# A change to a kernel

A Trainium2 kernel in raw Bass. Each change is traced through the code before it is run; then its result is given, and at the end why.

## The inputs

From the reference program:

~~~python
D_MODEL = 1024
BATCH = 1
SEQ = 512
DEPTH = 1
MEM_LEN = 256
A_HEADS = 4
A_QK_DIM = 64
A_V_DIM = 2 * A_QK_DIM
B_HEADS = 4
B_HEAD_DIM = 64
DILATED_PATTERNS = ((128, 1), (512, 4), (2048, 16))
DILATED_BLK = 128
C_HEADS = 4
C_HEAD_DIM = 64
IDX_HEADS = 8
IDX_DIM = 64
TOPK_MAX = 256
IN_SPLITS = (
    A_HEADS * 2 * A_QK_DIM,
    A_HEADS * 2 * A_QK_DIM,
    A_HEADS * A_V_DIM,
    B_HEADS * B_HEAD_DIM,
    B_HEADS * B_HEAD_DIM,
    B_HEADS * B_HEAD_DIM,
    C_HEADS * C_HEAD_DIM,
    C_HEADS * C_HEAD_DIM,
    C_HEADS * C_HEAD_DIM,
    IDX_HEADS * IDX_DIM,
    IDX_DIM,
    IDX_HEADS,
)
N_IN = 3656
MIX_WIDTH = A_HEADS * A_V_DIM + B_HEADS * B_HEAD_DIM + C_HEADS * C_HEAD_DIM
REL_BUCKETS = 32
REL_MAX_DIST = 2048
N_BIAS_HEADS = A_HEADS + B_HEADS + C_HEADS
MEM_HEADS = 4
MEM_HEAD_DIM = D_MODEL // MEM_HEADS
D_FF = 2816
CONV_WIDTH = 3
Q_BLK = 128
EPS = 1e-6
NEG = -1e30
DEPTH_2 = 2
RMS_EPS = 1e-6
MACARON_WEIGHT = 0.5
N_ODD = DEPTH_2 // 2
def setup_inputs(seed=0):
    out = dict(first_inputs(seed))
    for name, value in second_inputs(seed + 1).items():
        if name != "x":
            out[name + "_2"] = value
    return out
def setup_inputs(seed=0):
    import zlib
    import numpy as np
    out = dict(_drawn_inputs(seed))
    spreads = {}
    factors = {'lam_q1': 8.0,
     'norm_mem': 3.576,
     'pool_scale_2': 3.64,
     'mla_q_norm_g_2': 8.0,
     'mla_kv_norm_g_2': 8.0}
    for name, (base, spread) in spreads.items():
        noise = np.random.default_rng([zlib.crc32(name.encode()), seed]).standard_normal(out[name].shape)
        drawn = base * np.exp(spread * noise) if base else spread * noise
        out[name] = __import__('jax').numpy.asarray(drawn.astype(out[name].dtype))
    for name, factor in factors.items():
        out[name] = (out[name] * factor).astype(out[name].dtype)
    return out
~~~

## The kernel

This version passes the check below. Parts that the changes do not touch are left out, as marked.

~~~python
import math
from contextlib import ExitStack
import numpy as np
import concourse.bass as bass
from concourse import mybir
F32 = mybir.dt.float32
F32R = mybir.dt.float32r
ALU = mybir.AluOpType
ACT = mybir.ActivationFunctionType
AX_X = mybir.AxisListType.X
P = 128
D = 1024
DC = D // P
T = 512
QT = T // P
M = 256
FF = 2816
FC = FF // P
EPS = 1e-6
NEG = -1e30
HEADS = 4
LAM_INIT = 0.8 - 0.6 * math.exp(-0.3 * 0)
TAKEN = -3e38
# ... lines 24 to 36 left out
PACKS, PACK_BASE = 0, {}
# ... lines 38 to 40 left out
AHEAD = 3
# ... lines 42 to 51 left out
COLS = {}
# ... lines 53 to 59 left out
    COLS[_name] = _c
    _c += _n
N_COLS = _c
# ... lines 63 to 65 left out
N_MIXER = 30
def value(i, step, const):
    return const if i is None else i * step + const
FILT_STEPS = 5
SPEC_DVE = 3 + FILT_STEPS * QT + 1
PARTS_DVE = SPEC_DVE + 18 + 1
# ... lines 72 to 77 stand in the diff
    def __call__(self, ins):
        ins.then_inc(self.sem, 1)
# ... lines 80 to 82 left out
        self.i, self.per, self.begin = i, per, self.n
# ... lines 84 to 91 stand in the diff
        place = {"at": start}
        def put(name, shape, dt=F32):
            n = 4
            for s in shape[1:]:
                n *= s
            n = (n + 31) // 32 * 32
            t = nc.alloc_sbuf_tensor_at(name, shape, dt, offset=place["at"])
            place["at"] += n
            return t
        return put, place
    start = (nc.sbuf_base + 63) // 64 * 64
    put, fixed = region(start)
# ... lines 104 to 108 left out
    ones = put("ones", [P, P])
    rstd = put("rstd", [P, T])
    sumsq = put("sumsq", [P, T])
    scratch_at = fixed["at"]
    scratch = put("scratch", [P, 4, T])
    squares = scratch[:, 0:2, :]
    gained = scratch[:, 2:4, :]
    cols = put("cols", [P, N_COLS])
    small = put("small", [P, 96])
    lin_at = fixed["at"]
    lin_hi = put("lin_hi", [P, DC, T], F32R)
    lin_lo = put("lin_lo", [P, DC, T], F32R)
    big_at = fixed["at"]
    end = nc.sbuf_usable_end
    def col(name, n=0, rows=P):
        return cols[0:rows, COLS[name] + n:COLS[name] + n + 1]
# ... lines 125 to 131 stand in the diff
    idx_w = small[:, 24:56]
    top8 = small[:, 56:64]
    put, m1 = region(big_at)
    proj = put("proj", [P, N_MIXER, T])
    o_hi = put("o_hi", [P, DC, T], F32R)
    o_lo = put("o_lo", [P, DC, T], F32R)
    table = put("table", [P, 2, T])
# ... lines 139 to 156 stand in the diff
    biasrow = put("biasrow", [12, WIDTH])
# ... lines 158 to 161 left out
    put, m2 = region(big_at)
# ... lines 163 to 167 left out
    mem_k = put("mem_k", [P, DC, M])
    mem_v = put("mem_v", [P, 2, D])
    mem_q = put("mem_q", [P, DC, T])
    rstd_mem = put("rstd_mem", [P, M])
    o2_hi = put("o2_hi", [P, DC, T], F32R)
# ... lines 173 to 179 stand in the diff
    act_lo = put("act_lo", [P, FC, T], F32R)
# ... lines 181 to 185 left out
    put, m3c = region(m3f)
# ... lines 187 to 189 left out
    put, m4 = region(big_at)
# ... lines 191 to 212 left out
    put, m4p = region(scratch_at)
# ... lines 214 to 219 left out
    put, m4s = region(spec_at)
# ... lines 221 to 226 left out
    put, m4f = region(fsum_at)
# ... lines 228 to 232 left out
    put, m4l = region(lin_at)
# ... lines 234 to 238 left out
    put, m4o = region(spec_at)
    o4_hi = put("o4_hi", [P, DC, T], F32R)
    o4_lo = put("o4_lo", [P, DC, T], F32R)
    put, m5 = region(big_at)
# ... lines 243 to 248 left out
    head_q = put("head_q", [P, 4, T])
    head_k = put("head_k", [P, 4, T])
    pair_v = put("pair_v", [P, 2, QT, P])
    o5_hi = put("o5_hi", [P, DC, T], F32R)
# ... lines 253 to 259 stand in the diff
    bias_scratch = nc.dram_tensor("bias_scratch", (12, P, WIDTH), F32, kind="Internal").ap()
# ... lines 261 to 264 left out
    outs_done = sem("outs_done")
# ... lines 266 to 279 left out
    stored = sem("stored")
# ... lines 281 to 295 left out
    idx_added = sem("idx_added")
    idx_selected = sem("idx_selected")
    lam_dot = sem("lam_dot")
    lam_exp = sem("lam_exp")
# ... lines 300 to 305 stand in the diff
    diff_done = sem("diff_done")
# ... lines 307 to 329 left out
    up_ready = sem("up_ready")
# ... lines 331 to 340 stand in the diff
            self.turned = s("turned")
# ... lines 342 to 351 stand in the diff
    def _(sp):
        for half in range(2):
            sp.dma_start(x[:, 4 * half:4 * half + 4, :], A["x_t"][:, 4 * half:4 * half + 4, :]).then_inc(x_arrived[half], 16)
        def load(n, i):
            m = value(i, 4, n)
            if i is not None or n >= 2:
                sp.wait_ge(low_split, value(i, 4, n - 1))
            sp.dma_start(raw[:, n % 2, :], A["packs"][bass.ds(m, 1), :, :].rearrange("a p f -> p (a f)")
# ... lines 360 to 381 stand in the diff
# ... lines 382 to 415 left out
        def project_out(phase, rhs, ready, packs_each=1, total=8):
            with pe.Fori(0, 2) as i:
                for j in range(4):
                    wait_bank(phase, i, 4, j)
# ... lines 420 to 431 stand in the diff
                    source, blocks = turn_blocks(u)
                    for b in range(blocks):
                        mm = pe.transpose(ps[:, 4 + u % 2, b * P:(b + 1) * P], source[:, b * P:(b + 1) * P], ident[:, :])
# ... lines 435 to 442 stand in the diff
        project("mixer", 28, LIN, (chunk_ready, 0), s=0)
        for j in range(28, 30):
            wait_bank("mixer", None, 4, j)
# ... lines 446 to 463 left out
        for qt in range(1, QT):
            for h in range(8):
# ... lines 466 to 468 left out
# ... lines 469 to 474 stand in the diff
            if u == 0:
# ... lines 476 to 483 stand in the diff
                h = hd % 4
# ... lines 485 to 491 stand in the diff
            pe.wait_ge(att1.turned_stored, 4 * (hd + 1))
            if hd:
                pe.wait_ge(att1.head_stored, hd)
            for j in range(QT):
                if hd < 4:
                    v, target = proj[:, AV + hd, j * P:(j + 1) * P], ps[:, 6, j * P:T]
                else:
# ... lines 499 to 501 left out
# ... lines 502 to 515 stand in the diff
            mm = pe.matmul(ps[:, STAT, 0:M], ones[:, :], mem_sq[:, k, :], start=(k == 0), stop=(k == DC - 1))
# ... lines 517 to 529 left out
        pe.wait_ge(outs_done, OUT_BASE["memory_out"])
# ... lines 531 to 540 stand in the diff
            pe.wait_ge(att2.turned_stored, 4 * (h + 1))
            for c in range(2):
                if h:
                    pe.wait_ge(out_ready, 2 * h - 1 + c)
                for j in range(2):
# ... lines 546 to 559 stand in the diff
# ... lines 560 to 638 left out
        for g in range(4):
# ... lines 640 to 647 stand in the diff
            mm = pe.matmul(ps[:, 4, :], ones[:, :], scratch[:, k, :], start=(k == 0), stop=(k == 1))
        mm.then_inc(lat_sums, 1)
        pe.matmul(ps[:, 5, :], ones[:, :], scratch[:, 2, :], start=True, stop=True).then_inc(lat_sums, 1)
# ... lines 651 to 681 left out
        def latent_scores(u):
            hd, qt = u // 4, u % 4
            if u == 0:
                up_project(0)
# ... lines 686 to 694 stand in the diff
                up_project(s // 8 + 1)
        def latent_product(hd):
            pe.wait_ge(att3.turned_stored, 4 * (hd + 1))
            if hd:
                pe.wait_ge(att3.head_stored, hd)
            r = 64 * (hd % 2)
            for j in range(QT):
# ... lines 702 to 713 stand in the diff
# ... lines 714 to 803 left out
        for qt in range(1, QT):
            for h in range(8):
# ... lines 806 to 808 left out
                act.activation(relu[:, n % 2, 0:(qt + 1) * P], ps[:, 4 + n % 2, 0:(qt + 1) * P], ACT.Relu,
                               scale=0.125).then_inc(idx_relu, 1)
                n += 1
        act.wait_ge(bias_stored, 16)
        def load_table(hd):
            src = bass.AP(bias_scratch.tensor, hd * P * WIDTH + P - 1, [[WIDTH - 1, P], [1, T]])
# ... lines 815 to 843 stand in the diff
            act.wait_ge(att1.head_done, hd + 1)
            if hd < 4:
                act.activation(diff_out[:, hd, :], ps[:, 6, :], ACT.Copy).then_inc(att1.head_stored, 1)
# ... lines 847 to 869 stand in the diff
        project("memory_q", 8, 1)
        for g in range(4):
# ... lines 872 to 898 stand in the diff
            act.dma_start(buf, A[name]).then_inc(hy_arrived, 16)
        act.dma_start(absdecay[:, :], A["decay"].broadcast_to([P, 4 * T])).then_inc(hy_arrived, 16)
# ... lines 901 to 919 left out
        base, outs = PACK_BASE["pool_hyena"] + AHEAD, OUT_BASE["pool_hyena"]
# ... lines 921 to 936 left out
        for k in range(DC):
            kk = (k + 4) % 8
# ... lines 939 to 946 stand in the diff
        act.activation(scratch[:, 0:3, :], cq[:, :, :], ACT.Square).then_inc(lat_squares, 1)
        for k in range(2):
            act.wait_ge(lat_sums, k + 1)
            act.activation(cq_root[:, k, :], ps[:, 4 + k, :], ACT.Sqrt, scale=1.0 / (256, 128)[k],
                           bias=eps_c).then_inc(lat_rooted, 1)
# ... lines 952 to 968 left out
        def latent_extra(u):
            if u % 8 == 4 and u // 8 < 7:
                up_stores(u // 8 + 1)
        def latent_outs(hd):
            r = 64 * (hd % 2)
# ... lines 974 to 983 stand in the diff
            act.wait_ge(renormed, 8 + d + 1)
            act.dma_start(out[:, d, :], x[:, d, :]).then_inc(stored, 16)
    @block.vector
    def _(dve):
        order = Order(dve, dve_order)
# ... lines 989 to 1083 left out
        order(dve.scalar_tensor_tensor(out=biasrow[:, 0:512], in0=ps[0:12, 2, :], scalar=8.0, in1=maskrow[:, 0:512],
                                       op0=ALU.mult, op1=ALU.add))
# ... lines 1086 to 1090 left out
        for qt in range(1, QT):
            nk = (qt + 1) * P
# ... lines 1093 to 1163 stand in the diff
                return
            r, chunk_ = 64 * (hd % 2), 4 + (hd - 4) // 2
# ... lines 1166 to 1186 stand in the diff
        for target, first in ((mem_k, 0), (memv_f, 8)):
            with dve.Fori(0, 2) as i:
                for j in range(4):
                    dve.wait_ge(packs_used, value(i, 4, base + first + j + 1))
                    dve.tensor_tensor(target[:, bass.ds(value(i, 4, j), 1), :].rearrange("p a t -> p (a t)"), ps[:, j, 0:M],
                                      rstd_mem[:, :], ALU.mult).then_inc(outs_done, 1)
        norm(1)
        base = PACK_BASE["memory_q"]
# ... lines 1195 to 1224 stand in the diff
                dve.scalar_tensor_tensor(out=x[:, d, :], in0=x[:, d, :], scalar=col(gain, d), in1=rstd[:, :], op0=ALU.mult,
                                         op1=ALU.mult).then_inc(renormed, 1)
                if s == 3:
# ... lines 1228 to 1233 stand in the diff
            order(dve.tensor_scalar(a, ps[0:64, 4 + l % 2, :], col("filter_b", l, 64), col("filter_freq", l, 64), ALU.add, ALU.mult))
# ... lines 1235 to 1261 left out
        n, first = 0, 3 + 5 * QT
# ... lines 1263 to 1312 left out
        first = 3 + 5 * QT + 18 + 8
# ... lines 1314 to 1341 left out
        for g in range(4):
            k = 4 + g
            dve.wait_ge(out_ready, 8 + k - 1)
            dve.wait_ge(hy_pe, first + 18 + g + 1)
            dve.tensor_scalar(o4[:, k % 2, :], ps[:, g, :], col("pool_scale", g), None, ALU.mult).then_inc(mixed_ready, 1)
# ... lines 1347 to 1354 stand in the diff
            dve.wait_ge(packs_used, base + j + 1)
            dve.tensor_tensor(cq[:, j, :], ps[:, j, :], rstd[:, :], ALU.mult).then_inc(outs_done, 1)
# ... lines 1357 to 1362 left out
        for b in range(4):
            ins = dve.tensor_tensor(head_k[64:96, b, :], roped[64:96, :], scratch[64:96, 3, :], ALU.add)
            if b < 3:
                order(ins)
            else:
                ins.then_inc(rope_ready, 1)
# ... lines 1369 to 1375 stand in the diff
            dve.wait_ge(lat_high, k + 1)
            dve.tensor_tensor(cq_lo[:, k, :], cq[:, k, :], cq_hi[:, k, :].bitcast(F32), ALU.subtract).then_inc(lat_ready, 1)
# ... lines 1378 to 1392 left out
        def latent_lows(hd):
            r = 64 * (hd % 2)
            dve.wait_ge(out_high, 24 + hd + 1)
            dve.tensor_tensor(o5_lo[r:r + 64, hd // 2, :], ps[r:r + 64, 6, :], o5_hi[r:r + 64, hd // 2, :].bitcast(F32),
# ... lines 1397 to 1407 stand in the diff
# ... lines 1408 to 1460 left out
    mixer = np.concatenate([
        w_in[:, 0:1024], w_in[:, 1536:2048], w_in[:, 2304:2816], w_in[:, 3072:iq_end], ik, ik, iw, none[:, 0:120],
        w_in[:, 1024:1536], w_in[:, 2048:2304], w_in[:, 2816:3072], none, none], 1)
# ... lines 1464 to 1466 left out
        at = (layer, which)
# ... lines 1468 to 1507 left out
    feeds, A = {}, {}
    for name, a in arrays.items():
        feeds[f"in_{name}"] = np.ascontiguousarray(a)
        A[name] = nc.dram_tensor(f"in_{name}", a.shape, mybir.dt.from_np(a.dtype), kind="ExternalInput").ap()
# ... lines 1512 to 1516 left out
~~~

## The check

Each version is built for the chip and then run in the instruction-level simulator with its race detector on. The run must end, and the outputs must be finite and agree with the reference within bounds. A version can fail by a data race, a semaphore race, a deadlock, NaN or inf, wrong values, a read of memory that it has not written, or a refusal by the build. The simulator fills memory that was never written with NaN and refuses most reads of bytes that still belong to an earlier tile. The race detector takes semaphore waits and drains, with what follows from them, as order. Queue order serves between TensorE's matmuls and transposes, except in the row-tile case below; on another engine it does not order a compute instruction's write after an earlier compute instruction's read, whatever the distance. It also counts as data races, when nothing orders them, two engines on one PSUM bank and 32-partition quadrant, reads included; two matmuls from different row tiles of one tiling mode into one bank and quadrant; and two Pool instructions in which different Q7 cores both read or both write the same 16 partitions, the cores being counted from each operand's start partition. A wait on an engine's compute instruction covers its earlier compute instructions. Most reads of SBUF or PSUM bytes last written under another tensor's name are refused, padding included.

## Change 1, to the kernel above

~~~diff
--- before.py
+++ after.py
@@ -72,6 +72,9 @@
 CONV_DVE = PARTS_DVE
 CONV_STEPS = 2 * QT + 1
 HY_LOADS = 10
+DIFF_SUMS = 23
+DIFF_SCALED = 30
+TOP_AT = (0, 0, 2 * P, 5 * P)
 class Order:
     def __init__(self, engine, sem):
         self.engine, self.sem, self.n, self.i, self.per = engine, sem, 0, None, 0
@@ -84,8 +87,10 @@
     def end(self, times):
         assert self.n - self.begin == self.per, (self.n - self.begin, self.per)
         self.n, self.i = self.begin + times * self.per, None
-def build_program(nc, A, out):
+DUMP = []
+def build_program(nc, A, out, upto=99):
     ctx = ExitStack()
+    packs_total = {1: 32, 2: 40, 3: 72, 4: 140, 5: 208, 6: 232, 7: 368, 8: 388}.get(upto, PACKS)
     def sem(name):
         return ctx.enter_context(nc.semaphore(name))
     def region(start):
@@ -125,7 +130,6 @@
     eps_c, lam_c, neglam_c = small[:, 0:1], small[:, 1:2], small[:, 2:3]
     lamsum = small[:, 4:6]
     lamexp = small[:, 6:8]
-    rowmax = small[:, 8:12]
     negmax = small[:, 12:16]
     expsum = small[:, 16:20]
     invsum = small[:, 20:24]
@@ -139,18 +143,13 @@
     topmask = put("topmask", [P, 9 * P])
     assert m1["at"] <= end, (m1["at"], end)
     put, m1l = region(lin_at)
-    probs = put("probs", [P, 2, 2, T])
+    probs = put("probs", [P, 4, T])
     probs_t = put("probs_t", [P, 2, QT, T])
     diff_out = put("diff_out", [P, HEADS, T])
     assert m1l["at"] <= big_at
-    put, m1b = region(lin_at + 8192)
-    relu = put("relu", [P, 2, T])
-    score = put("score", [P, T])
-    work = put("work", [P, T])
-    put, m1c = region(lin_at + 8192)
-    diff_root = put("diff_root", [P, HEADS, T])
-    diff_sq = put("diff_sq", [P, HEADS, T])
-    assert m1c["at"] <= lin_at + 24576
+    relu = nc.alloc_sbuf_tensor_at("relu", [P, 2, T], F32, offset=lin_at + 8192)
+    diff_sq = nc.alloc_sbuf_tensor_at("diff_sq", [P, HEADS, T], F32, offset=big_at + N_MIXER * T * 4)
+    diff_root = nc.alloc_sbuf_tensor_at("diff_root", [P, HEADS, T], F32, offset=big_at + (N_MIXER + DC) * T * 4)
     put, m1d = region(big_at + 61440)
     onehot = put("onehot", [32, WIDTH])
     relb = put("relb", [32, 12])
@@ -173,7 +172,7 @@
     o2_lo = put("o2_lo", [P, DC, T], F32R)
     assert m2["at"] <= end, (m2["at"], end)
     put, m2l = region(lin_at)
-    mprobs = put("mprobs", [P, 2, 1, M])
+    mprobs = put("mprobs", [P, 3, M])
     mprobs_t = put("mprobs_t", [P, 2, 2, T])
     put, m3 = region(big_at)
     act_hi = put("act_hi", [P, FC, T], F32R)
@@ -253,7 +252,7 @@
     o5_lo = put("o5_lo", [P, DC, T], F32R)
     assert m5["at"] <= end, (m5["at"], end)
     put, m5l = region(lin_at)
-    lprobs = put("lprobs", [P, 2, 1, T])
+    lprobs = put("lprobs", [P, 3, T])
     lprobs_t = put("lprobs_t", [P, 2, QT, T])
     ps = ctx.enter_context(nc.psum_tensor("ps", [P, 8, T], F32))
     STAT = 7
@@ -300,6 +299,7 @@
     mixer_consts = sem("mixer_consts")
     diff_squares = sem("diff_squares")
     diff_sums = sem("diff_sums")
+    diff_sums_read = sem("diff_sums_read")
     diff_rooted = sem("diff_rooted")
     diff_scaled = sem("diff_scaled")
     diff_high = sem("diff_high")
@@ -331,10 +331,9 @@
     up_stored = sem("up_stored")
     up_roped = sem("up_roped")
     class Attend:
-        def __init__(self, name, base_o):
+        def __init__(self, name, units, per_head, maps, slots, lag):
             s = lambda what: sem(f"{name}_{what}")
             self.scores_ready = s("scores_ready")
-            self.scores_read = s("scores_read")
             self.max_ready = s("max_ready")
             self.exp_ready = s("exp_ready")
             self.probs_ready = s("probs_ready")
@@ -342,10 +341,22 @@
             self.turned_stored = s("turned_stored")
             self.head_done = s("head_done")
             self.head_stored = s("head_stored")
-            self.base_o = base_o
-    att1 = Attend("mixer", 0)
-    att2 = Attend("memory", 0)
-    att3 = Attend("latent", 0)
+            self.units, self.per_head, self.maps, self.slots, self.lag = units, per_head, maps, slots, lag
+        def before(self, u):
+            return max([0] + [v + 1 for v in range(u) if set(self.slots(v)) & set(self.slots(u))])
+        def turned_at(self, s):
+            return [u for u in range(self.units) if u + self.lag(u) == s]
+        def heads_at(self, s, later):
+            return [u // 4 for u in self.turned_at(s - later) if u % 4 == 3]
+        def steps(self, later):
+            return range(self.units + self.lag(self.units - 1) + later)
+        def exps_before(self, u):
+            return sum(self.maps(v) for v in range(u))
+    att1 = Attend("mixer", 48, 1, lambda u: 2 if u < 16 else 1,
+                  lambda u: [2 * (u % 2), 2 * (u % 2) + 1] if u < 16 else [u % 4], lambda u: 2 if u < 16 else 3)
+    att2 = Attend("memory", 16, 2, lambda u: 1, lambda u: [u % 3], lambda u: 2)
+    att3 = Attend("latent", 64, 1, lambda u: 1, lambda u: [u % 3], lambda u: 2)
+    SCORE_BANK = (0, 1, STAT)
     block = ctx.enter_context(nc.Block())
     LIN = (lin_hi, lin_lo)
     @block.sync
@@ -360,22 +371,23 @@
                          if i is not None else A["packs"][n]).then_inc(raw_arrived[n % 2], 16)
         for n in range(4):
             load(n, None)
-        with sp.Fori(0, PACKS // 4 - 1) as i:
+        with sp.Fori(0, packs_total // 4 - 1) as i:
             for n in range(4, 8):
                 load(n, i)
-        for n in range(PACKS, PACKS + AHEAD):
+        for n in range(packs_total, packs_total + AHEAD):
             load(n, None)
-        sp.wait_ge(stored, 16 * DC)
+        if upto == 99:
+            sp.wait_ge(stored, 16 * DC)
     @block.gpsimd
     def _(pool):
         def split_low(n, i):
             pool.wait_ge(high_split, value(i, 4, n + 1))
             pool.tensor_tensor(wlo[:, n % 4, :], raw[:, n % 2, :], whi[:, n % 4, :].bitcast(F32),
                                ALU.subtract).then_inc(low_split, 1)
-        with pool.Fori(0, PACKS // 4) as i:
+        with pool.Fori(0, packs_total // 4) as i:
             for n in range(4):
                 split_low(n, i)
-        for n in range(PACKS, PACKS + AHEAD):
+        for n in range(packs_total, packs_total + AHEAD):
             split_low(n, None)
     @block.tensor
     def _(pe):
@@ -420,12 +432,11 @@
                     for c in range(packs_each):
                         pack(phase, i, 4 * packs_each, packs_each * j + c, ps[:, j, :], rhs, chunk0=8 * c,
                              chunks=min(8, total - 8 * c), total=total, ready=ready if j == 0 else None)
-        def attend(A_, units, scores, turn_blocks, product, extra=None):
-            for s in range(units + 3):
-                if s < units:
+        def attend(A_, scores, turn_blocks, product, extra=None):
+            for s in A_.steps(2):
+                if s < A_.units:
                     scores(s)
-                if 0 <= s - 2 < units:
-                    u = s - 2
+                for u in A_.turned_at(s):
                     pe.wait_ge(A_.probs_ready, u + 1)
                     if u >= 2:
                         pe.wait_ge(A_.turned_stored, u - 1)
@@ -435,8 +446,8 @@
                     mm.then_inc(A_.turned, 1)
                 if extra:
                     extra(s)
-                if s >= 3 and (s - 3) % 4 == 3:
-                    product((s - 3) // 4)
+                for hd in A_.heads_at(s, 1):
+                    product(hd)
         pe.wait_ge(consts_arrived, 32)
         pe.wait_ge(mixer_consts, 16 * 5)
         pe.wait_ge(dve_order, 1)
@@ -469,6 +480,8 @@
                 pe.matmul(ps[:, 4 + n % 2, 0:(qt + 1) * P], proj[r:r + 64, IQ + h // 2, qt * P:(qt + 1) * P],
                           proj[r:r + 64, IK, 0:(qt + 1) * P], start=True, stop=True).then_inc(idx_logits, 1)
                 n += 1
+        if upto < 2:
+            return
         def mixer_scores(u):
             hd, qt = u // 4, u % 4
             nk = (qt + 1) * P
@@ -476,8 +489,8 @@
                 pe.wait_ge(v_stored, 8)
                 pe.wait_ge(biasrow_ready, 1)
                 pe.wait_ge(idx_added, 24)
-            if u >= 2:
-                pe.wait_ge(att1.scores_read, u - 1)
+            if att1.before(u):
+                pe.wait_ge(att1.max_ready, att1.before(u))
             if hd < 4:
                 maps = [(AQ + hd, AK + hd, 0), (AQ + hd, AK + hd, 64)]
             else:
@@ -485,7 +498,7 @@
                 q0, k0 = (BQ, BK) if hd < 8 else (CQ, CK)
                 maps = [(q0 + h // 2, k0 + h // 2, 64 * (h % 2))]
             for m, (q, k, r) in enumerate(maps):
-                mm = pe.matmul(ps[:, 2 * (u % 2) + m, 0:nk], proj[r:r + 64, q, qt * P:(qt + 1) * P],
+                mm = pe.matmul(ps[:, att1.slots(u)[m], 0:nk], proj[r:r + 64, q, qt * P:(qt + 1) * P],
                                proj[r:r + 64, k, 0:nk], start=True, stop=True)
             mm.then_inc(att1.scores_ready, 1)
         def mixer_product(hd):
@@ -502,14 +515,19 @@
                     v, target = proj[:, tile, j * P + r:j * P + r + 64], ps[r:r + 64, 6, j * P:T]
                 mm = pe.matmul(target, v, probs_t[:, hd % 2, j, j * P:T], start=(j == 0), stop=(j == QT - 1))
             mm.then_inc(att1.head_done, 1)
-        attend(att1, 48, mixer_scores, lambda u: (probs[:, u % 2, 0, :], u % 4 + 1), mixer_product)
-        for h in range(HEADS):
-            pe.wait_ge(diff_squares, h + 1)
-            pe.wait_ge(att1.scores_read, 48)
-            pe.matmul(ps[:, h, :], ones[:, :], diff_sq[:, h, :], start=True, stop=True).then_inc(diff_sums, 1)
+        def mixer_extra(s):
+            h = s - DIFF_SUMS
+            if 0 <= h < HEADS:
+                pe.wait_ge(diff_squares, h + 1)
+                if h:
+                    pe.wait_ge(diff_sums_read, h)
+                pe.matmul(ps[:, STAT, :], ones[:, :], diff_sq[:, h, :], start=True, stop=True).then_inc(diff_sums, 1)
+        attend(att1, mixer_scores, lambda u: (probs[:, att1.slots(u)[0], :], u % 4 + 1), mixer_product, extra=mixer_extra)
         pe.wait_ge(att1.head_stored, 12)
         pe.wait_ge(diff_done, HEADS)
         project_out("mixer_out", (o_hi, o_lo), None)
+        if upto < 3:
+            return
         pe.wait_ge(mem_squares, 1)
         pe.wait_ge(root_ready, 1)
         for k in range(DC):
@@ -531,10 +549,10 @@
         pe.wait_ge(memv_stored, 4)
         def memory_scores(u):
             h, qt = u // 4, u % 4
-            if u >= 2:
-                pe.wait_ge(att2.exp_ready, u - 1)
+            if att2.before(u):
+                pe.wait_ge(att2.exp_ready, att2.before(u))
             for c in range(2):
-                mm = pe.matmul(ps[:, u % 2, 0:M], mem_q[:, 2 * h + c, qt * P:(qt + 1) * P], mem_k[:, 2 * h + c, :],
+                mm = pe.matmul(ps[:, SCORE_BANK[u % 3], 0:M], mem_q[:, 2 * h + c, qt * P:(qt + 1) * P], mem_k[:, 2 * h + c, :],
                                start=(c == 0), stop=(c == 1))
             mm.then_inc(att2.scores_ready, 1)
         def memory_product(h):
@@ -546,14 +564,20 @@
                     mm = pe.matmul(ps[:, 2 + c, :], mem_v[:, j, (2 * h + c) * P:(2 * h + c + 1) * P],
                                    mprobs_t[:, h % 2, j, :], start=(j == 0), stop=(j == 1))
                 mm.then_inc(att2.head_done, 1)
-        attend(att2, 16, memory_scores, lambda u: (mprobs[:, u % 2, 0, :], 2), memory_product)
+        attend(att2, memory_scores, lambda u: (mprobs[:, u % 3, :], 2), memory_product)
         project_out("memory_out", (o2_hi, o2_lo), (out_ready, 0))
+        if upto < 4:
+            return
         def feed_forward(name, s, hidden_base):
             project(name + "_up", 2 * FC, LIN, (chunk_ready, 8 * s), s=s)
             project_out(name + "_down", (act_hi, act_lo), (hidden_low, hidden_base), packs_each=3, total=FC)
         feed_forward("conv", 2, 0)
+        if upto < 5:
+            return
         stats(3)
         feed_forward("ffn0", 4, FC)
+        if upto < 6:
+            return
         pe.wait_ge(hy_arrived, 16 * HY_LOADS)
         for l in range(3):
             if l:
@@ -640,8 +664,12 @@
             pe.matmul(ps[:, g, :], poolw[:, g, :], pooled[:, g, :], start=True, stop=True).then_inc(hy_pe, 1)
         pe.wait_ge(out_ready, 16)
         project_out("pool_hyena_out", (o4_hi, o4_lo), None)
+        if upto < 7:
+            return
         feed_forward("ffn1", 6, 2 * FC)
         feed_forward("ffn2", 7, 3 * FC)
+        if upto < 8:
+            return
         project("mla_down", 4, LIN, (chunk_ready, 64), s=8)
         pe.wait_ge(lat_squares, 1)
         for k in range(2):
@@ -686,9 +714,9 @@
             if u % 8 == 0:
                 pe.wait_ge(up_stored, 5 * (u // 8) + 5)
                 pe.wait_ge(up_roped, 2 * (u // 8) + 2)
-            if u >= 2:
-                pe.wait_ge(att3.exp_ready, u - 1)
-            pe.matmul(ps[:, u % 2, :], head_q[0:96, hd % 4, qt * P:(qt + 1) * P], head_k[0:96, hd % 4, :],
+            if att3.before(u):
+                pe.wait_ge(att3.exp_ready, att3.before(u))
+            pe.matmul(ps[:, SCORE_BANK[u % 3], :], head_q[0:96, hd % 4, qt * P:(qt + 1) * P], head_k[0:96, hd % 4, :],
                       start=True, stop=True).then_inc(att3.scores_ready, 1)
         def latent_extra(s):
             if s % 8 == 4 and s // 8 < 7:
@@ -702,12 +730,15 @@
                 mm = pe.matmul(ps[r:r + 64, 6, :], pair_v[:, (hd // 2) % 2, j, r:r + 64],
                                lprobs_t[:, hd % 2, j, :], start=(j == 0), stop=(j == QT - 1))
             mm.then_inc(att3.head_done, 1)
-        attend(att3, 64, latent_scores, lambda u: (lprobs[:, u % 2, 0, :], 4), latent_product,
+        attend(att3, latent_scores, lambda u: (lprobs[:, u % 3, :], 4), latent_product,
                extra=latent_extra)
         pe.wait_ge(att3.head_stored, MLA_HEADS)
         project_out("mla_out", (o5_hi, o5_lo), None)
+        if upto < 9:
+            return
         feed_forward("ffn3", 9, 4 * FC)
         stats(10)
+        return
     @block.scalar
     def _(act):
         order = Order(act, act_order)
@@ -815,29 +846,30 @@
             act.dma_start(table[:, hd % 2, :], src).then_inc(table_arrived[hd % 2], 16)
         load_table(0)
         load_table(1)
-        def attend(A_, units, exps, store_to, outs, extra=None):
-            for s in range(units + 4):
-                if s < units:
+        if upto < 2:
+            return
+        def attend(A_, exps, store_to, outs, extra=None):
+            for s in A_.steps(3):
+                if s < A_.units:
                     exps(s)
-                    if extra:
-                        extra(s)
-                if 0 <= s - 2 < units:
-                    u = s - 2
+                if extra:
+                    extra(s)
+                for u in A_.turned_at(s):
                     act.wait_ge(A_.turned, u + 1)
                     if u // 4 >= 2:
                         act.wait_ge(A_.head_done, (u // 4 - 1) * A_.per_head)
                     target, blocks = store_to(u)
                     act.activation(target, ps[:, 4 + u % 2, 0:blocks * P].rearrange("p (b q) -> p b q", q=P),
                                    ACT.Copy).then_inc(A_.turned_stored, 1)
-                if s >= 4 and (s - 4) % 4 == 3:
-                    outs((s - 4) // 4)
+                for hd in A_.heads_at(s, 2):
+                    outs(hd)
         def mixer_exps(u):
             hd, qt = u // 4, u % 4
-            b, nk = u % 2, (qt + 1) * P
+            nk = (qt + 1) * P
             act.wait_ge(att1.max_ready, u + 1)
-            for m in range(2 if hd < 4 else 1):
-                act.activation(probs[:, b, m, 0:nk], probs[:, b, m, 0:nk], ACT.Exp, bias=negmax[:, 2 * b + m:2 * b + m + 1],
-                               accum_out=expsum[:, 2 * b + m:2 * b + m + 1]).then_inc(att1.exp_ready, 1)
+            for b in att1.slots(u):
+                act.activation(probs[:, b, 0:nk], probs[:, b, 0:nk], ACT.Exp, scale=-1.0, bias=negmax[:, b:b + 1],
+                               accum_out=expsum[:, b:b + 1]).then_inc(att1.exp_ready, 1)
             if qt == 3 and hd + 2 < 12:
                 load_table(hd + 2)
         def mixer_outs(hd):
@@ -847,23 +879,29 @@
             else:
                 r, chunk_ = 64 * (hd % 2), 4 + (hd - 4) // 2
                 act.activation(o_hi[r:r + 64, chunk_, :], ps[r:r + 64, 6, :], ACT.Copy).then_inc(out_high, 1)
-        att1.per_head = 1
-        act.wait_ge(idx_selected, 3)
-        attend(att1, 48, mixer_exps, lambda u: (probs_t[:, (u // 4) % 2, 0:u % 4 + 1, (u % 4) * P:(u % 4 + 1) * P], u % 4 + 1),
-               mixer_outs)
-        for h in range(HEADS):
-            act.activation(diff_sq[:, h, :], diff_out[:, h, :], ACT.Square).then_inc(diff_squares, 1)
-        act.wait_ge(diff_sums, HEADS)
-        act.activation(diff_root[:, :, :], ps[:, 0:4, :], ACT.Sqrt, scale=1.0 / P, bias=eps_c).then_inc(diff_rooted, 1)
-        for h in range(HEADS):
-            act.wait_ge(diff_scaled, h + 1)
-            act.activation(o_hi[:, h, :], diff_out[:, h, :], ACT.Copy).then_inc(diff_high, 1)
+        def mixer_extra(s):
+            if s == DIFF_SUMS - 2:
+                for h in range(HEADS):
+                    act.activation(diff_sq[:, h, :], diff_out[:, h, :], ACT.Square).then_inc(diff_squares, 1)
+            if s == DIFF_SUMS + 6:
+                act.wait_ge(diff_sums_read, HEADS)
+                order(act.activation(diff_root[:, :, :], diff_root[:, :, :], ACT.Ln))
+                act.activation(diff_root[:, :, :], diff_root[:, :, :], ACT.Exp, scale=-0.5).then_inc(diff_rooted, 1)
+            h = s - DIFF_SCALED - 1
+            if 0 <= h < HEADS:
+                act.wait_ge(diff_scaled, h + 1)
+                act.activation(o_hi[:, h, :], diff_out[:, h, :], ACT.Copy).then_inc(diff_high, 1)
+        act.wait_ge(idx_added, 24)
+        attend(att1, mixer_exps, lambda u: (probs_t[:, (u // 4) % 2, 0:u % 4 + 1, (u % 4) * P:(u % 4 + 1) * P], u % 4 + 1),
+               mixer_outs, extra=mixer_extra)
         act.dma_start(mem[:, :, :], A["mem_t"]).then_inc(mem_arrived, 16)
         act.wait_ge(mem_arrived, 16)
         act.activation(mem_sq[:, :, :], mem[:, :, :], ACT.Square).then_inc(mem_squares, 1)
         act.wait_ge(mem_gained, DC)
         act.activation(mem_hi[:, :, :], mem[:, :, :], ACT.Copy).then_inc(mem_high, 1)
         residual("mixer_out", 1)
+        if upto < 3:
+            return
         act.wait_ge(mem_sums, 1)
         act.activation(rstd_mem[:, :], ps[:, STAT, 0:M], ACT.Sqrt, scale=1.0 / D, bias=eps_c).then_inc(mem_rooted, 1)
         split_only("memory_kv", 16)
@@ -872,27 +910,33 @@
             act.wait_ge(memv_turned, g + 1)
             act.activation(mem_v[:, :, 2 * g * P:2 * (g + 1) * P], ps[:, 4 + g % 2, :].rearrange("p (t c) -> p t c", t=2),
                            ACT.Copy).then_inc(memv_stored, 1)
-        def plain_exps(A_, buf, scale, n):
+        def plain_exps(A_, buf, n):
             def exps(u):
+                b = u % 3
                 act.wait_ge(A_.max_ready, u + 1)
-                if u >= 2:
-                    act.wait_ge(A_.turned, u - 1)
-                act.activation(buf[:, u % 2, 0, :], ps[:, u % 2, 0:n], ACT.Exp, scale=scale, bias=negmax[:, u % 2:u % 2 + 1],
-                               accum_out=expsum[:, u % 2:u % 2 + 1]).then_inc(A_.exp_ready, 1)
+                if A_.before(u):
+                    act.wait_ge(A_.turned, A_.before(u))
+                act.activation(buf[:, b, :], ps[:, SCORE_BANK[b], 0:n], ACT.Exp, bias=negmax[:, b:b + 1],
+                               accum_out=expsum[:, b:b + 1]).then_inc(A_.exp_ready, 1)
             return exps
         def memory_outs(h):
             for c in range(2):
                 act.wait_ge(att2.head_done, 2 * h + c + 1)
                 act.activation(o2_hi[:, 2 * h + c, :], ps[:, 2 + c, :], ACT.Copy).then_inc(out_high, 1)
-        att2.per_head = 2
-        attend(att2, 16, plain_exps(att2, mprobs, 1.0 / 16, M),
+        attend(att2, plain_exps(att2, mprobs, M),
                lambda u: (mprobs_t[:, (u // 4) % 2, :, (u % 4) * P:(u % 4 + 1) * P], 2), memory_outs)
         residual("memory_out", 2)
+        if upto < 4:
+            return
         feed_forward(0, "conv", 2, conv=True)
+        if upto < 5:
+            return
         root(3)
         for d in range(DC):
             chunk(4, d, None, (renormed, 0))
         feed_forward(1, "ffn0", 4)
+        if upto < 6:
+            return
         for part, (buf, name) in enumerate([(dcos[:, :, :], "dcos"), (dsin[:, :, :], "dsin"), (zpos[:, :], "zpos"),
                                             (fw[0:33, 0, :], "fw1"), (fw[:, 1, :], "fw2"), (fw[:, 2, :], "fw3"),
                                             (hy_wout[:, :], "fw_out"), (nyrow[:, :], "nyrow"), (poolw[:, :, :], "pool_w")]):
@@ -939,8 +983,12 @@
             act.wait_ge(mixed_ready, k + 1)
             act.activation(o4_hi[:, kk, :], o4[:, k % 2, :], ACT.Copy).then_inc(out_high, 1)
         residual("pool_hyena_out", 6)
+        if upto < 7:
+            return
         feed_forward(2, "ffn1", 6)
         feed_forward(3, "ffn2", 7)
+        if upto < 8:
+            return
         act.dma_start(rope[64:P, :], A["rope"]).then_inc(lat_arrived, 16)
         project("mla_down", 4, 8)
         act.wait_ge(outs_done, OUT_BASE["mla_down"] + 3)
@@ -974,10 +1022,11 @@
             act.wait_ge(att3.head_done, hd + 1)
             act.activation(o5_hi[r:r + 64, hd // 2, :], ps[r:r + 64, 6, :], ACT.Copy).then_inc(out_high, 1)
         up_stores(0)
-        att3.per_head = 1
-        attend(att3, 64, plain_exps(att3, lprobs, 96.0 ** -0.5, T),
+        attend(att3, plain_exps(att3, lprobs, T),
                lambda u: (lprobs_t[:, (u // 4) % 2, :, (u % 4) * P:(u % 4 + 1) * P], 4), latent_outs, extra=latent_extra)
         residual("mla_out", 9)
+        if upto < 9:
+            return
         feed_forward(4, "ffn3", 9)
         root(10)
         for d in range(DC):
@@ -1093,71 +1142,68 @@
             for h in range(8):
                 dve.wait_ge(idx_relu, n + 1)
                 w = idx_w[:, qt * 8 + h:qt * 8 + h + 1]
+                score = topmask[:, TOP_AT[qt]:TOP_AT[qt] + nk]
                 if h == 0:
-                    ins = dve.tensor_scalar(score[:, 0:nk], relu[:, n % 2, 0:nk], w, None, ALU.mult)
+                    ins = dve.tensor_scalar(score, relu[:, n % 2, 0:nk], w, None, ALU.mult)
                 else:
                     dve.wait_ge(idx_added, n)
-                    ins = dve.scalar_tensor_tensor(out=score[:, 0:nk], in0=relu[:, n % 2, 0:nk], scalar=w, in1=score[:, 0:nk],
+                    ins = dve.scalar_tensor_tensor(out=score, in0=relu[:, n % 2, 0:nk], scalar=w, in1=score,
                                                    op0=ALU.mult, op1=ALU.add)
                 ins.then_inc(idx_added, 1)
                 n += 1
             dve.wait_ge(idx_added, n)
             order(dve.tensor_tensor(score[:, qt * P:nk], score[:, qt * P:nk], diagmask[:, :], ALU.add))
-            source = score
-            for r in range(16):
-                order(dve.max(top8, source[:, 0:nk]))
-                order(dve.match_replace(out=work[:, 0:nk], in_to_replace=top8, in_values=source[:, 0:nk], imm_value=TAKEN))
-                source = work
-            at = (0, 0, 2 * P, 5 * P)[qt]
-            dve.tensor_scalar(topmask[:, at:at + nk], work[:, 0:nk], 2.0 * NEG, 8.0 * NEG, ALU.is_ge,
-                              ALU.mult).then_inc(idx_selected, 1)
-        def attend(A_, units, scoring, norming, lows, extra=None):
-            for s in range(units + 5):
-                if s < units:
+        def top_round(qt, r):
+            score = topmask[:, TOP_AT[qt]:TOP_AT[qt] + (qt + 1) * P]
+            order(dve.max(top8, score))
+            order(dve.match_replace(out=score, in_to_replace=top8, in_values=score, imm_value=TAKEN))
+            if r == 15:
+                ins = dve.tensor_scalar(score, score, 2.0 * NEG, 8.0 * NEG, ALU.is_ge, ALU.mult)
+                ins.then_inc(idx_selected, 1)
+                dve.wait_ge(idx_selected, qt)
+        if upto < 2:
+            return
+        def attend(A_, scoring, norming, lows, extra=None):
+            for s in A_.steps(4):
+                if s < A_.units:
                     scoring(s)
-                    if extra:
-                        extra(s)
-                if 0 <= s - 1 < units:
+                if 0 <= s - 1 < A_.units:
                     norming(s - 1)
-                if s >= 5 and (s - 5) % 4 == 3:
-                    lows((s - 5) // 4)
+                if extra:
+                    extra(s)
+                for hd in A_.heads_at(s, 3):
+                    lows(hd)
         def mixer_scoring(u):
             hd, qt = u // 4, u % 4
-            b, nk = u % 2, (qt + 1) * P
-            maps = 2 if hd < 4 else 1
+            slots, nk = att1.slots(u), (qt + 1) * P
             dve.wait_ge(table_arrived[hd % 2], 16 * (hd // 2 + 1))
             bias = table[:, hd % 2, T - nk:T]
             if hd >= 8 and qt:
-                at = (0, 0, 2 * P, 5 * P)[qt]
-                order(dve.tensor_tensor(scratch[:, 0, 0:nk], bias, topmask[:, at:at + nk], ALU.add))
+                order(dve.tensor_tensor(scratch[:, 0, 0:nk], bias, topmask[:, TOP_AT[qt]:TOP_AT[qt] + nk], ALU.add))
                 bias = scratch[:, 0, 0:nk]
             dve.wait_ge(att1.scores_ready, u + 1)
-            if u >= 2:
-                dve.wait_ge(att1.turned, u - 1)
-            for m in range(maps):
-                ins = dve.tensor_tensor_reduce(out=probs[:, b, m, 0:nk], in0=ps[:, 2 * b + m, 0:nk], in1=bias, scale=0.125,
-                                               scalar=-3e38, op0=ALU.add, op1=ALU.max, accum_out=rowmax[:, 2 * b + m:2 * b + m + 1])
-                if m == maps - 1:
-                    ins.then_inc(att1.scores_read, 1)
-                    dve.wait_ge(att1.scores_read, u + 1)
-                else:
-                    order(ins)
-            dve.tensor_scalar(negmax[:, 2 * b:2 * b + maps], rowmax[:, 2 * b:2 * b + maps], -1.0, None,
-                              ALU.mult).then_inc(att1.max_ready, 1)
+            if att1.before(u):
+                dve.wait_ge(att1.turned, att1.before(u))
+            for b in slots:
+                ins = dve.tensor_tensor_reduce(out=probs[:, b, 0:nk], in0=ps[:, b, 0:nk], in1=bias, scale=-0.125,
+                                               scalar=3e38, op0=ALU.add, op1=ALU.min, accum_out=negmax[:, b:b + 1])
+                if b == slots[-1]:
+                    ins.then_inc(att1.max_ready, 1)
+                    if hd >= 8 and qt:
+                        dve.wait_ge(att1.max_ready, u + 1)
         def mixer_norming(u):
-            hd, qt = u // 4, u % 4
-            b, nk = u % 2, (qt + 1) * P
-            maps = 2 if hd < 4 else 1
-            dve.wait_ge(att1.exp_ready, 2 * u + 2 if hd < 4 else 16 + u + 1)
-            order(dve.reciprocal(invsum[:, 2 * b:2 * b + maps], expsum[:, 2 * b:2 * b + maps]))
-            p0, p1 = probs[:, b, 0, 0:nk], probs[:, b, 1, 0:nk]
-            first = dve.tensor_scalar(p0, p0, invsum[:, 2 * b:2 * b + 1], None, ALU.mult)
-            if maps == 1:
+            slots, nk = att1.slots(u), (u % 4 + 1) * P
+            b = slots[0]
+            dve.wait_ge(att1.exp_ready, att1.exps_before(u + 1))
+            order(dve.reciprocal(invsum[:, b:slots[-1] + 1], expsum[:, b:slots[-1] + 1]))
+            p0 = probs[:, b, 0:nk]
+            first = dve.tensor_scalar(p0, p0, invsum[:, b:b + 1], None, ALU.mult)
+            if len(slots) == 1:
                 first.then_inc(att1.probs_ready, 1)
                 return
             order(first)
-            order(dve.tensor_tensor(invsum[:, 2 * b + 1:2 * b + 2], invsum[:, 2 * b + 1:2 * b + 2], neglam_c, ALU.mult))
-            dve.scalar_tensor_tensor(out=p0, in0=p1, scalar=invsum[:, 2 * b + 1:2 * b + 2], in1=p0, op0=ALU.mult,
+            order(dve.tensor_tensor(invsum[:, b + 1:b + 2], invsum[:, b + 1:b + 2], neglam_c, ALU.mult))
+            dve.scalar_tensor_tensor(out=p0, in0=probs[:, b + 1, 0:nk], scalar=invsum[:, b + 1:b + 2], in1=p0, op0=ALU.mult,
                                      op1=ALU.add).then_inc(att1.probs_ready, 1)
         def mixer_lows(hd):
             if hd < 4:
@@ -1166,21 +1212,33 @@
             dve.wait_ge(out_high, hd - 3)
             dve.tensor_tensor(o_lo[r:r + 64, chunk_, :], ps[r:r + 64, 6, :], o_hi[r:r + 64, chunk_, :].bitcast(F32),
                               ALU.subtract).then_inc(att1.head_stored, 1)
-        attend(att1, 48, mixer_scoring, mixer_norming, mixer_lows)
-        dve.wait_ge(diff_rooted, 1)
-        order(dve.reciprocal(diff_root[:, :, :], diff_root[:, :, :]))
-        for h in range(HEADS):
-            dve.scalar_tensor_tensor(out=diff_out[:, h, :], in0=diff_out[:, h, :], scalar=small[:, 3:4], in1=diff_root[:, h, :],
-                                     op0=ALU.mult, op1=ALU.mult).then_inc(diff_scaled, 1)
-        for h in range(HEADS):
-            dve.wait_ge(diff_high, h + 1)
-            dve.tensor_tensor(o_lo[:, h, :], diff_out[:, h, :], o_hi[:, h, :].bitcast(F32), ALU.subtract).then_inc(diff_done, 1)
+        def mixer_extra(s):
+            if s < 32:
+                for n in range(3 * s // 2, 3 * (s + 1) // 2):
+                    top_round(1 + n // 16, n % 16)
+            h = s - DIFF_SUMS - 1
+            if 0 <= h < HEADS:
+                dve.wait_ge(diff_sums, h + 1)
+                dve.tensor_scalar(diff_root[:, h, :], ps[:, STAT, :], 1.0 / P, EPS, ALU.mult, ALU.add).then_inc(diff_sums_read, 1)
+            h = s - DIFF_SCALED
+            if 0 <= h < HEADS:
+                dve.wait_ge(diff_rooted, 1)
+                dve.scalar_tensor_tensor(out=diff_out[:, h, :], in0=diff_out[:, h, :], scalar=small[:, 3:4],
+                                         in1=diff_root[:, h, :], op0=ALU.mult, op1=ALU.mult).then_inc(diff_scaled, 1)
+            h = s - DIFF_SCALED - 5
+            if 0 <= h < HEADS:
+                dve.wait_ge(diff_scaled, HEADS)
+                dve.wait_ge(diff_high, h + 1)
+                dve.tensor_tensor(o_lo[:, h, :], diff_out[:, h, :], o_hi[:, h, :].bitcast(F32), ALU.subtract).then_inc(diff_done, 1)
+        attend(att1, mixer_scoring, mixer_norming, mixer_lows, extra=mixer_extra)
         dve.wait_ge(mem_squares, 1)
         for k in range(DC):
             dve.tensor_scalar(mem[:, k, :], mem[:, k, :], col("norm_memkv", k), None, ALU.mult).then_inc(mem_gained, 1)
         dve.wait_ge(mem_high, 1)
         dve.tensor_tensor(mem_lo[:, :, :], mem[:, :, :], mem_hi[:, :, :].bitcast(F32), ALU.subtract).then_inc(mem_ready, 1)
         residual("mixer_out", 1)
+        if upto < 3:
+            return
         dve.wait_ge(mem_rooted, 1)
         order(dve.reciprocal(rstd_mem[:, :], rstd_mem[:, :]))
         base = PACK_BASE["memory_kv"]
@@ -1195,30 +1253,36 @@
         with dve.Fori(0, 2) as i:
             for j in range(4):
                 dve.wait_ge(packs_used, value(i, 4, base + j + 1))
-                dve.tensor_tensor(mem_q[:, bass.ds(value(i, 4, j), 1), :].rearrange("p a t -> p (a t)"), ps[:, j, :],
-                                  rstd[:, :], ALU.mult).then_inc(outs_done, 1)
-        def plain_scoring(A_, scale, n):
+                dve.scalar_tensor_tensor(out=mem_q[:, bass.ds(value(i, 4, j), 1), :].rearrange("p a t -> p (a t)"),
+                                         in0=ps[:, j, :], scalar=1.0 / 16, in1=rstd[:, :], op0=ALU.mult,
+                                         op1=ALU.mult).then_inc(outs_done, 1)
+        def plain_scoring(A_, n):
             def scoring(u):
+                b = u % 3
                 dve.wait_ge(A_.scores_ready, u + 1)
-                order(dve.tensor_reduce(rowmax[:, u % 2:u % 2 + 1], ps[:, u % 2, 0:n], AX_X, ALU.max))
-                dve.tensor_scalar(negmax[:, u % 2:u % 2 + 1], rowmax[:, u % 2:u % 2 + 1], -scale, None,
-                                  ALU.mult).then_inc(A_.max_ready, 1)
+                dve.tensor_reduce(negmax[:, b:b + 1], ps[:, SCORE_BANK[b], 0:n], AX_X, ALU.max,
+                                  negate=True).then_inc(A_.max_ready, 1)
             return scoring
         def plain_norming(A_, buf):
             def norming(u):
+                b = u % 3
                 dve.wait_ge(A_.exp_ready, u + 1)
-                order(dve.reciprocal(invsum[:, u % 2:u % 2 + 1], expsum[:, u % 2:u % 2 + 1]))
-                p = buf[:, u % 2, 0, :]
-                dve.tensor_scalar(p, p, invsum[:, u % 2:u % 2 + 1], None, ALU.mult).then_inc(A_.probs_ready, 1)
+                order(dve.reciprocal(invsum[:, b:b + 1], expsum[:, b:b + 1]))
+                p = buf[:, b, :]
+                dve.tensor_scalar(p, p, invsum[:, b:b + 1], None, ALU.mult).then_inc(A_.probs_ready, 1)
             return norming
         def memory_lows(h):
             for c in range(2):
                 k = 2 * h + c
                 dve.wait_ge(out_high, 8 + k + 1)
                 dve.tensor_tensor(o2_lo[:, k, :], ps[:, 2 + c, :], o2_hi[:, k, :].bitcast(F32), ALU.subtract).then_inc(out_ready, 1)
-        attend(att2, 16, plain_scoring(att2, 1.0 / 16, M), plain_norming(att2, mprobs), memory_lows)
+        attend(att2, plain_scoring(att2, M), plain_norming(att2, mprobs), memory_lows)
         residual("memory_out", 2)
+        if upto < 4:
+            return
         feed_forward(0, "conv", 2, conv=True, factor=1.0)
+        if upto < 5:
+            return
         def renorm(s, gain, count):
             norm(s)
             for d in range(DC):
@@ -1228,6 +1292,8 @@
                     chunk(4, d, None, (renormed, 0))
         renorm(3, "norm_final", 0)
         feed_forward(1, "ffn0", 4)
+        if upto < 6:
+            return
         for l in range(3):
             a, r = scratch[0:64, 0, :], scratch[0:64, 1, :]
             dve.wait_ge(hy_pe, l + 1)
@@ -1347,8 +1413,12 @@
             dve.wait_ge(out_high, 16 + k + 1)
             dve.tensor_tensor(o4_lo[:, g, :], o4[:, k % 2, :], o4_hi[:, g, :].bitcast(F32), ALU.subtract).then_inc(out_ready, 1)
         residual("pool_hyena_out", 6)
+        if upto < 7:
+            return
         feed_forward(2, "ffn1", 6)
         feed_forward(3, "ffn2", 7)
+        if upto < 8:
+            return
         norm(8)
         base = PACK_BASE["mla_down"]
         for j in range(3):
@@ -1369,7 +1439,8 @@
         for k in range(2):
             dve.wait_ge(lat_rooted, k + 1)
             order(dve.reciprocal(cq_root[:, k, :], cq_root[:, k, :]))
-        for k, gain in enumerate([col("q_norm", 0), col("q_norm", 1), col("kv_norm")]):
+        order(dve.tensor_scalar(small[:, 64:66], cols[:, COLS["q_norm"]:COLS["q_norm"] + 2], 96.0 ** -0.5, None, ALU.mult))
+        for k, gain in enumerate([small[:, 64:65], small[:, 65:66], col("kv_norm")]):
             dve.scalar_tensor_tensor(out=cq[:, k, :], in0=cq[:, k, :], scalar=gain, in1=cq_root[:, k // 2, :], op0=ALU.mult,
                                      op1=ALU.mult).then_inc(lat_normed, 1)
         for k in range(3):
@@ -1397,11 +1468,16 @@
                               ALU.subtract).then_inc(att3.head_stored, 1)
         dve.wait_ge(rope_ready, 1)
         rotations(0)
-        attend(att3, 64, plain_scoring(att3, 96.0 ** -0.5, T), plain_norming(att3, lprobs), latent_lows, extra=latent_extra)
+        attend(att3, plain_scoring(att3, T), plain_norming(att3, lprobs), latent_lows, extra=latent_extra)
         residual("mla_out", 9)
+        if upto < 9:
+            return
         feed_forward(4, "ffn3", 9)
         renorm(10, "final_norm_g", 8)
+    _L = dict(locals())
     ctx.close()
+    if DUMP:
+        DUMP[0](nc, _L)
 def tiles(w):
     k, n = w.shape
     return w.reshape(k // P, P, n // P, P).transpose(2, 1, 0, 3).reshape(n // P, P, k)
~~~

### Trace

1. Hunks in diff order.
- Constants DIFF_SUMS=23, DIFF_SCALED=30, TOP_AT; `upto=99` and `packs_total`, with early returns; DUMP.
- `rowmax` is dropped. `probs` becomes [P,4,T]. `relu` is placed at lin_at+8192, `diff_sq` over o_hi chunks 0-3, `diff_root` over o_lo chunks 0-3; `score` and `work` are dropped.
- `mprobs` and `lprobs` get three slots.
- `scores_read` is dropped and `diff_sums_read` added. Attend gains slots, lags and step helpers; SCORE_BANK=(0,1,7).
- PE: attend loop, mixer/memory/latent score waits, diff sums inside the loop in bank 7.
- ACT: exps, and Ln/Exp in place of Sqrt. DVE: negated min-reduce, top-k spread over the mixer steps, diff work inside the loop, scales folded into mem_q and the q gain.

2. Stubs: with `upto=99` the dictionary has no such key, so `packs_total` is PACKS. No `if upto < k` fires, and `upto == 99` keeps the stored wait. DUMP is empty. The full program is emitted.

3. Space: probs 8192 + probs_t 16384 + diff_out 8192 = 32768 bytes, exactly lin_hi plus lin_lo. The assert allows equality. lprobs 6144 + lprobs_t 16384 = 22528 also fits.

4. Is relu overwritten by probs_t too early? PE waits `idx_added` 24 before the first score and ACT waits it before the loop, so every DVE read of relu has ended. Banks 4 and 5 are free of ACT's relu reads by the same chain.

5. Mixer slots: u=0 uses 0,1; u=1 uses 2,3; u=16..19 use 0..3.
- before(2)=1, before(16)=15, before(17)=15, before(18)=16, before(20)=17.
- PE waits max_ready to that count before rewriting a bank. The last reduce carries max_ready and covers the first.
- DVE waits turned to the same count before rewriting probs. For u=20 it needs u=16 turned, which PE does at step 19, after probs_ready 17 from DVE step 17. No cycle.

6. Are negmax, expsum and invsum reused safely? Scoring u waits for the old user's turn, which rests on probs_ready and hence on exp_ready. Old reads of all three columns have ended. exps_before gives 2 at u=0, 32 at u=15, 33 at u=16 and 64 at u=47, matching one increment per slot.

7. Signs: out = -(s+8·bias)/8, and the min of that is -max. Exp with scale -1 and bias negmax gives exp(logit-max). The start value 3e38 suits a min. Masks become large positive and then exp gives 0.

8. Top-k: step s runs n from 3s//2 to 3(s+1)//2: one round at s=0, two at s=1, n=46 and 47 at s=31. That is 48 rounds. TOP_AT slices 0-256, 256-640, 640-1152 fill 9P exactly. Each max and replace goes through `order`, and the final tensor_scalar is waited by idx_selected qt. The first topmask use is u=32, after step 31. In hd>=8 the scratch row's reuse is guarded by `dve.wait_ge(att1.max_ready, u + 1)`.

9. Diff sums. ACT squares at s=21; PE sums at 23..26; DVE reads bank 7 at 24..27 and increments diff_sums_read; ACT Ln at 29 waits 4; DVE scales at 30..33; ACT copies at 31..34; DVE lows at 35..38. At PE step 24, h=1 waits diff_sums_read 1 from DVE step 24. That step needs scores_ready 25, given earlier in PE step 24, and exps(23), which need only earlier turns. It advances.

10. Overlays: the o_hi copy over diff_sq follows diff_sums_read 4, so PE has read it. o_lo over diff_root follows diff_scaled 4. Each buffer is written under its own name before being read. Ln is ordered before Exp, and 1/sqrt(mean+EPS) equals exp(-0.5·ln). Bank 7 is rewritten after diff_sums_read, and later only past diff_done.

11. Is the Square of diff_out[:,3] ordered after its ACT write? outs(3) falls at ACT step 19 (u=15 turned at 17, plus 2); the squares are at step 21. At step 21 ACT has waited max_ready 22, where DVE has passed norming(19); exps(19) precedes outs(3) on ACT. The wait on turned 18 proves turned_stored 16 only. head_stored 4 is first awaited by PE at step 23. So no semaphore chain covers this write; only queue order does. Between them stand exps(20), the store of u=17, exps(21) and three Squares. The Trainium skill measures stale reads for consecutive ops and says an intervening op removes them on VectorE; ScalarE is a strict FIFO. The check's stated denial concerns a write after an earlier read, which this is not. A risk remains, of a reported race.

12. Loop ends: PE runs 53 steps, ACT 54, DVE 55. Head 11 (u=47, turned at 50) has its product at 51, outs at 52, lows at 53. All inside. Head 3's gap at step 18 has no turn and nothing waits on one.

13. Memory: before(3)=1 and before(15)=13. PE waits exp_ready, ACT waits turned, and DVE's negmax rewrite follows scores_ready and so exp_ready. Banks 0,1,7 avoid turns in 4,5 and products in 2,3. Bank 7's earlier statistics were read before the outs_done that PE waits for. The 1/16 in mem_q replaces the exp scale once.

14. Latent: the same three slots, products in bank 6. The banks of up_project lie in left-out lines, so its use of bank 7 cannot be confirmed or denied. The q gain times 96^-0.5 passes linearly through up-projection and rotation. `small[:,64:66]` lies inside 96 columns and is written under `order` before its use. Moving DVE's extra after norming needs only exps of the previous step, so it closes no cycle.

15. Weighing: counts, slots, masks and overlays close. The riskiest new access is the Square of diff_out[:,3] two steps after its write on the same ACT queue, held by in-order issue with several ops between rather than by a semaphore. The forecast leans to a pass, with a data race as the main alternative.

Verdict before the run: it passes the check (chance of passing: 62 in 100).

### Result

The version failed with a data race.

~~~text
RaceCondition: Single-core race (core 0)
READ(diff_out_69) without proper synchronization with prior op WRITE(diff_out_69) which is Activation instruction #157, but this READ is only synchronized with Activation instructions through #154.
Prior Instruction I-7098 : ACT Activation wait:S[mixer_head_done]>=4 out=[dt.float32@diff_out_69_set+1536:[[2048, 128], [1, 512]]] in=[dt.float32@ps_set+3072:[[4096, 128], [1, 512]], 0, 1, 0] func=ActivationFunctionType.Copy  update:S[mixer_head_stored]++1
Current Instruction I-7109 : ACT Activation out=[dt.float32@diff_sq_71_set+1536:[[2048, 128], [1, 512]]] in=[dt.float32@diff_out_69_set+1536:[[2048, 128], [1, 512]], 0, 1, 0] func=ActivationFunctionType.Square  update:S[diff_squares]++1
~~~

## Trying a fix

Step 11 found this. The WRITE, I-7098, is head 3's Copy, which raises `mixer_head_stored` to 4; the READ, I-7109, is its Square. That Square counts as synchronized only through Activation #154, short of #157. One wait on `head_stored` before the Squares closes it.

~~~diff
--- before.py
+++ after.py
@@ -882,4 +882,5 @@
         def mixer_extra(s):
             if s == DIFF_SUMS - 2:
+                act.wait_ge(att1.head_stored, HEADS)
                 for h in range(HEADS):
                     act.activation(diff_sq[:, h, :], diff_out[:, h, :], ACT.Square).then_inc(diff_squares, 1)
~~~

Count 4 comes from the Copies of heads 0 to 3, issued by ACT step 19, before the wait at step 21, so it cannot block itself. The fifth increment needs head 4's product, which PE issues only after `head_stored` 4, so the wait is not racy. No space or count changes. The remaining risk is a hidden second fault, for instance latent bank 7 against left-out `up_project` lines, or an overlay on left-out tensors. Chance of passing: 77 in 100.

The patched version passed the check.

The run confirms that one completion wait clears the reported race and that no second fault fails the check; the patched version was not run on a chip. It cures the fault. The one wait for `HEADS` covers all four Squares, so a wait for each head would add little. It gives up only the overlap of the first Squares with an unfinished Copy. The same check passed the risk named over left-out `up_project` lines.

## Why change 1 failed

The deciding rule is the check's: semaphore waits and drains order accesses, and between compute instructions queue order serves only on TensorE. A read of an ACT result by ACT therefore needs a wait or a drain that proves the write complete.

Before change 1 the Squares stood after the whole attention loop. By then ACT had waited for `max_ready` 48, which rests on Exps far later than head 3's Copy.

On a chip, harm is unlikely. The VectorE page measures stale same-engine reads, a ScalarE case included, and finds one intervening DVE op removes them. Here six ACT operations intervene: two Exps, one store, three Squares. That is likely the checker only; not run.

The trace in hindsight. Step 11 went wrong only in its finding. It reached the exact pair, the right steps and the right coverage ("So no semaphore chain covers this write; only queue order does"). It then let the pair pass because "The check's stated denial concerns a write after an earlier read, which this is not." That took a narrower denial for a grant. The check text counts waits and drains as order and grants queue order only between TensorE instructions, so the step's own count already decided the case. Strict FIFO states issue order, not completion. Step 15 repeated the error by calling the pair "held by in-order issue".

Other recounted numbers hold: 48 rounds, `before(20)` = 17, head 4's product at PE step 23. Step 8 has one harmless slip: `if hd >= 8 and qt` skips u=32, so the first use of `topmask` is u=33, still after step 31. The trace named no second fault, and the patched version showed none.

To carry over. When work on any engine but TensorE is moved, for example from behind a loop into it, trace for each read of that engine's own earlier output what the waits and drains before it, with what follows from them, prove complete; if that stops short of the write, this checker reports a race however many instructions lie between.
